# A change to a kernel

A Trainium2 kernel in raw Bass. Each change is traced through the code before it is run; then its result is given, and at the end why.

## The inputs

From the reference program:

~~~python
D_MODEL = 1024
BATCH = 1
SEQ = 1024
DEPTH = 2
N_MIXERS = 2
N_HY_LAYERS = (DEPTH + 1) // 2
N_AT_LAYERS = DEPTH // 2
HEAD_DIM = 64
D_MIX = D_MODEL
MEM_LEN = 256
MEM_HEADS = 4
D_MEM = MEM_HEADS * HEAD_DIM
D_MAIN = D_MIX - D_MEM
N_Q_HEADS = D_MAIN // HEAD_DIM
N_KV_HEADS = 4
GQA_GROUP = N_Q_HEADS // N_KV_HEADS
Q_BLOCK = 128
GRID_W = 64
ROPE_THETA = 10000.0
ROPE_AXIS_DIM = HEAD_DIM // 2
HY_ORDER = 2
HY_SHORT = 3
HY_BANDS = 16
HY_EMB = 1 + 2 * HY_BANDS
HY_FILT = 64
HY_DECAY_TARGET = 1e-2
HY_FAST_PCT = 0.3
HY_SLOW_PCT = 1.5
N_EXPERTS = 16
EC_CAPACITY_FACTOR = 2
EXPERT_FF = 768
NORM_EPS = 1e-6
D_IN_HY = 3 * D_MAIN + D_MEM
D_IN_AT = D_MAIN + 2 * N_KV_HEADS * HEAD_DIM + D_MEM
N_EVEN = (DEPTH + 1) // 2
N_ODD = DEPTH // 2
DN_ALPHA = (2.0 * DEPTH) ** 0.25
DN_BETA = (8.0 * DEPTH) ** -0.25
RNN_WIDTH = D_MODEL // 2
RNN_HEADS = 8
RNN_HEAD_DIM = RNN_WIDTH // RNN_HEADS
CONV_WIDTH = 4
RG_C = 8.0
MLA_HEADS = 8
MLA_NOPE = 64
MLA_ROPE = 32
MLA_V = 64
def setup_inputs(seed=0):
    out = dict(first_inputs(seed))
    for name, value in second_inputs(seed + 1).items():
        if name != "x":
            out[name + "_2"] = value
    return out
def setup_inputs(seed=0):
    import zlib
    import numpy as np
    out = dict(_drawn_inputs(seed))
    spreads = {}
    factors = {'ffn_norm_g': 2.925,
     'mem_norm_g': 8.0,
     'hy_filt_b1': 8.0,
     'hy_filt_b2': 8.0,
     'hy_filt_freq': 8.0,
     'at_q_norm_g': 8.0,
     'at_k_norm_g': 8.0,
     'ab_conv_b_2': 3.322,
     'ab_gate_a_b_2': 28.665,
     'ab_gate_x_b_2': 8.0,
     'mla_q_norm_2': 8.0,
     'mla_kv_norm_2': 8.0,
     'mla_w_uq_2': 2.734,
     'ssd_conv_b_2': 5.395,
     'ssd_norm_2': 2.978,
     'ssd_ln_b_2': 2.761}
    for name, (base, spread) in spreads.items():
        noise = np.random.default_rng([zlib.crc32(name.encode()), seed]).standard_normal(out[name].shape)
        drawn = base * np.exp(spread * noise) if base else spread * noise
        out[name] = __import__('jax').numpy.asarray(drawn.astype(out[name].dtype))
    for name, factor in factors.items():
        out[name] = (out[name] * factor).astype(out[name].dtype)
    return out
~~~

## The kernel

This version passes the check below. Parts that the changes do not touch are left out, as marked.

~~~python
import math
from contextlib import ExitStack
import numpy as np
import concourse.bass as bass
from concourse import mybir
from concourse.alu_op_type import AluOpType as ALU
ACT = mybir.ActivationFunctionType
AXL = mybir.AxisListType
F32 = mybir.dt.float32
U32 = mybir.dt.uint32
I32 = mybir.dt.int32
F32R = mybir.dt.float32r
T = 1024
D = 1024
NT = 8
# ... lines 16 to 20 left out
class Engine:
    def __init__(self, name):
        self.name, self.rows, self.sem, self.n, self.seen = name, [], None, 0, {}
    def wait(self, *waits):
        for w in flat(waits):
            if w is not None and self.seen.get(id(w[0]), 0) < w[1]:
                self.seen[id(w[0])] = w[1]
                self.rows.append(("wait", w[0], w[1]))
    def op(self, fn, *waits):
        self.wait(*waits)
        self.n += 1
        self.rows.append(("op", fn, self.sem, 1))
        return (self.sem, self.n)
# ... lines 34 to 36 left out
    def emit(self, eng):
        for r in self.rows:
            if r[0] == "wait":
                eng.wait_ge(r[1], r[2])
# ... lines 41 to 50 left out
class Slot:
    def __init__(self, ap, sem):
        self.ap, self.sem, self.n, self.free = ap, sem, 0, []
class Ring:
    def __init__(self, slots):
        self.slots, self.i = slots, 0
    def get(self):
        s = self.slots[self.i % len(self.slots)]
        self.i += 1
        return s
class Prog:
    def __init__(self, nc, ctx):
        self.nc, self.ctx = nc, ctx
        self.S, self.V, self.A, self.T, self.G = (Engine(n) for n in ("sync", "vector", "scalar", "tensor", "gpsimd"))
        self.engines = [self.S, self.V, self.A, self.T, self.G]
        self.dsems = {False: [], True: []}
        self.dcount = {}
        self.ps = ctx.enter_context(nc.psum_tensor("ps", [128, 8, 512], F32))
        self.names = 0
        self.stack = None
        self.phase_n = 0
        self.begin()
    def begin(self):
        ends = [(e.sem, e.n) for e in self.engines if e.sem is not None and e.n]
# ... lines 75 to 78 left out
        for e in self.engines:
            e.wait(ends)
            e.sem, e.n = self.ctx.enter_context(self.nc.semaphore(f"{e.name}{self.phase_n}")), 0
        self.phase_n += 1
        self.used = {False: 0, True: 0}
    def sb(self, shape, dt=F32, keep=False):
        self.names += 1
        return (self.ctx if keep else self.stack).enter_context(self.nc.sbuf_tensor(f"t{self.names}", shape, dt))
    def slot(self, ap):
        return Slot(ap, {})
    def ring(self, n, shape, dt=F32):
        return Ring([self.slot(self.sb(shape, dt)[:]) for _ in range(n)])
    def bank_ring(self, banks):
        out = []
        for b in banks:
            s = Slot(self.ps[:, b, :], None)
            out.append(s)
        return Ring(out)
    def dma(self, q, slot, out, in_, *waits, **kw):
        q.wait(*waits)
        sem, n = self.dma_sem(q, slot)
        q.rows.append(("op", lambda e: e.dma_start(out, in_, **kw), sem, 16))
        return (sem, n)
    def dma_sem(self, q, slot):
        soft = q is self.G
        if soft not in slot.sem:
            pool, i = self.dsems[soft], self.used[soft]
            self.used[soft] += 1
            if i == len(pool):
                pool.append(self.ctx.enter_context(self.nc.semaphore(f"dma{'p' if soft else 'h'}{i}")))
            slot.sem[soft] = pool[i]
        sem = slot.sem[soft]
        n = self.dcount.get(id(sem), (sem, 0))[1] + 16
        self.dcount[id(sem)] = (sem, n)
        return sem, n
    def load(self, slot, in_, out=None, q=None):
        return self.dma(q or self.S, slot, slot.ap if out is None else out, in_, slot.free)
    def const(self, shape, in_, dt=F32, keep=False):
        t = self.sb(shape, dt, keep)
        s = self.slot(t[:])
        return t, self.dma(self.S, s, t[:], in_, allow_slow_non_contiguous=True)
    def finish(self):
# ... lines 121 to 125 left out
        S, V, A, TT, G = self.S, self.V, self.A, self.T, self.G
# ... lines 127 to 141 left out
    def act(self, out, in_, func, *w, bias=0.0, scale=1.0, accum=None):
        if accum is None:
            return self.A.op(lambda e: e.activation(out, in_, func, bias=bias, scale=scale), *w)
        return self.A.op(lambda e: e.activation(out, in_, func, bias=bias, scale=scale, accum_out=accum), *w)
    def tt(self, out, a, b, op, *w, eng=None):
        return (eng or self.V).op(lambda e: e.tensor_tensor(out, a, b, op), *w)
    def ts(self, out, a, s1, op0, *w, s2=None, op1=None, eng=None):
        if op1 is None:
            return (eng or self.V).op(lambda e: e.tensor_scalar(out, a, s1, None, op0), *w)
        return (eng or self.V).op(lambda e: e.tensor_scalar(out, a, s1, s2, op0, op1), *w)
    def stt(self, out, a, s, b, op0, op1, *w):
        return self.V.op(lambda e: e.scalar_tensor_tensor(out=out, in0=a, scalar=s, in1=b, op0=op0, op1=op1), *w)
    def copy(self, out, in_, *w, eng=None):
        eng = eng or self.V
        if eng is self.A:
            return self.act(out, in_, ACT.Copy, *w)
        return eng.op(lambda e: e.tensor_copy(out, in_), *w)
    def recip(self, out, in_, *w):
        return self.V.op(lambda e: e.reciprocal(out, in_), *w)
    def mm(self, out, lhsT, rhs, start, stop, *w, sig=False):
        f = lambda e: e.matmul(out, lhsT, rhs, start=start, stop=stop)
        return self.T.op(f, *w) if sig else self.T.quiet(f, *w)
    def tr(self, out, in_, ident, *w, sig=False):
        f = lambda e: e.transpose(out, in_, ident)
        return self.T.op(f, *w) if sig else self.T.quiet(f, *w)
def wview(w):
    return w.rearrange("(k p) n -> p k n", p=128)
def bc(ap, shape):
    while len(ap.shape) < len(shape):
        ap = ap.unsqueeze(len(ap.shape))
    return ap.to_broadcast(shape)
def row_bc(ap, n):
    return ap.rearrange("(a n) -> a n", a=1).to_broadcast([128, n])
# ... lines 175 to 182 left out
def transpose_tile(P, C, x, out, banks, waits, g=None, gt=None):
    done = []
    for k4 in range(2):
        ps = banks.get()
        for j in range(4):
            k = k4 * 4 + j
            m = P.tr(ps.ap[:, j * 128:(j + 1) * 128], x[:, k * 128:(k + 1) * 128], C["ident"],
                     waits, C["ready"], ps.free, sig=(j == 3))
        o, pv = out[:, k4 * 4:k4 * 4 + 4, :], ps.ap.rearrange("p (k t) -> p k t", k=4)
# ... lines 192 to 195 left out
        ps.free = [ev]
        done += [m, ev]
    return done
def split(P, v, hi, lo, waits, free, eng=None):
    a = P.act(hi, v, ACT.Copy, waits, free)
    b = P.tt(lo, v, hi.bitcast(F32), ALU.subtract, a, waits, free, eng=eng)
    return [a, b]
# ... lines 203 to 205 left out
    return P.mm(out, A[1], B[0], False, stop, sig=sig)
class Pair:
    def __init__(self, hi, lo):
        self.hi, self.lo = hi, lo
    def __getitem__(self, k):
        return (self.hi[k], self.lo[k])
def pair(P, shape):
    return Pair(P.sb(shape, F32R)[:], P.sb(shape, F32R)[:])
class Weights:
    def __init__(self, P, K, width, nraw=3, nsplit=2, eng=None):
        self.P, self.eng = P, eng
        self.raw = P.ring(nraw, [128, K, width])
        self.out = Ring([Slot(pair(P, [128, K, width]), None) for _ in range(nsplit)])
        self.loaded = []
    def load(self, src):
        K, n = src.shape[1], src.shape[2]
        r = self.raw.get()
        self.loaded.append((r, K, n, self.P.load(r, src, out=r.ap[:, 0:K, 0:n])))
# ... lines 224 to 228 left out
        r.free = t
# ... lines 230 to 234 left out
    nxt = W.next()
# ... lines 236 to 242 left out
def norm_transpose(P, C, src, g, nt, out, keep_rows=None, row_g=None):
    xr = P.ring(nt, [128, D])
    vr = P.ring(2, [128, 8, 128])
    st = P.sb([128, 3, nt])
# ... lines 247 to 251 left out
    banks = P.bank_ring([0, 1, 2, 3])
    sb = row_stats(P, C, [x.ap for x in xs], loads, st, vr.slots[0].ap.rearrange("p k n -> p (k n)"), D, C["eps6"])
# ... lines 254 to 264 left out
        cols = slice(t * 128, (t + 1) * 128)
        v.free = split(P, v.ap, out.hi[:, :, cols], out.lo[:, :, cols], d, [], P.G if t % 2 else None)
        toks.append(v.free)
    return toks
def gemm_a(P, w, cols0, uT, ready, evac, W, banks, tcols=T):
    wv = wview(w)
    def body(i, blk, wt):
        for e in range(2):
            for half in range((tcols + 511) // 512):
                n = min(512, tcols - half * 512)
                ps = banks.get()
                for k in range(8):
                    m = mm3(P, ps.ap[:, 0:n], blk[:, k, e * 128:(e + 1) * 128], uT[:, k, half * 512:half * 512 + n],
                            k == 0, k == 7, wt, ready, ps.free, sig=(k == 7))
                ps.free = [evac(2 * i + e, half, ps.ap[:, 0:n], m)]
        return m
    each_block(W, [wv[:, :, c:c + 256] for c in cols0], body)
def gemm_b(P, w, cols0, uT, ready, evac, W, banks, nt=NT):
    wv = wview(w)
    def body(i, blk, wt):
        for t in range(nt):
            ps = banks.get()
            for k in range(8):
                m = mm3(P, ps.ap[:, 0:256], uT[:, k, t * 128:(t + 1) * 128], blk[:, k, 0:256],
                        k == 0, k == 7, wt, ready[t] if len(ready) == nt else ready, ps.free, sig=(k == 7))
            ps.free = [evac(i, t, ps.ap[:, 0:256], m)]
        return m
    each_block(W, [wv[:, :, c:c + 256] for c in cols0], body)
# ... lines 293 to 296 left out
    W = Weights(P, 4, 512)
# ... lines 298 to 325 left out
        y.free = [m]
# ... lines 327 to 329 left out
    done = None
    def run(on_done):
        nonlocal done
        done = on_done
# ... lines 334 to 336 left out
    C = {}
# ... lines 338 to 345 left out
    uT = pair(P, [128, 8, 256])
    ready = norm_transpose(P, C, mem, g, 2, uT)
    W = Weights(P, 8, 256)
    st = P.ring(2, [128, 256])
    banks = P.bank_ring([4, 5, 6, 7])
    for i in range(2):
        def ka(e, half, ps, m, i=i):
# ... lines 353 to 356 left out
        def va(ci, t, ps, m, i=i):
# ... lines 358 to 361 left out
        gemm_a(P, w_kv[i], [0], uT, ready, ka, W, banks, tcols=256)
        gemm_b(P, w_kv[i], [256], uT, ready, va, W, banks, nt=2)
def phase_hy_in(P, C, x, g, w_in, short_w, ucD, cqD):
    P.begin()
    uT = pair(P, [128, 8, T])
    sw, swt = P.const([128, 3, 18], short_w.rearrange("j (k p) -> p j k", p=128))
    ready = norm_transpose(P, C, x, g, NT, uT)
    W = Weights(P, 8, 256, eng=P.G)
    raw = P.ring(2, [128, T])
    outr = P.ring(2, [128, T])
    banks = P.bank_ring([4, 5, 6, 7])
# ... lines 373 to 397 left out
    return P.ts(x, x, 3.1415925, ALU.min, b, s2=-3.1415925, op1=ALU.max)
def phase_filters(P, C, w1, b1, w2, b2, w3, freq, featT, decay, cosF, sinF, KD, inv):
    P.begin()
    ft, t0 = P.const([33, T], featT)
    w1s, t1 = P.const([33, 64], w1)
    w2s, t2 = P.const([64, 64], w2)
    w3s, t3 = P.const([64, 3072], w3)
    fb, t4 = P.const([64, 1], freq.rearrange("(p a) -> p a", a=1))
    b1s, t5 = P.const([64, 1], b1.rearrange("(p a) -> p a", a=1))
    b2s, t6 = P.const([64, 1], b2.rearrange("(p a) -> p a", a=1))
    cs, t7 = P.const([128, 8, 512], wview(cosF))
    sn, t8 = P.const([128, 8, 512], wview(sinF))
    h = P.sb([64, 2, T])
    tmp = P.sb([64, T])
    ones = P.sb([128, 128])
    on = P.V.op(lambda e: e.memset(ones[:], 1.0))
    rdy = None
    for i, (wt, src, bs) in enumerate(((w1s, ft, b1s), (w2s, h[:, 0, :], b2s))):
        for half in range(2):
# ... lines 417 to 421 left out
        rdy = P.act(h[:, i, :], h[:, i, :], ACT.Sin, b)
    hs, hd = P.sb([128, 8, 768]), P.sb([128, 8, 768])
    dr = P.ring(2, [128, 768])
# ... lines 425 to 429 left out
        banks = P.bank_ring([0, 1, 2, 3, 4, 5])
# ... lines 431 to 472 left out
def dft_quad(P, quad, cs, sn, zc, zs, m4, hf, waits):
    ps = quad.get()
    cols = slice(hf * 384, hf * 384 + 384)
    for q, (tab, z) in enumerate(((cs, zc), (cs, zc), (sn, zs), (sn, zs))):
# ... lines 477 to 483 left out
    tmp = P.copy(out[:, 2, :], ps.ap[:, 1, :], m, free, eng=P.A)
# ... lines 485 to 489 left out
def phase_conv(P, C, ucD, KD, inv, skip, cosF, sinF, cosI, sinI, yD):
    P.begin()
    cs, t1 = P.const([128, 8, 512], wview(cosF))
    sn, t2 = P.const([128, 8, 512], wview(sinF))
    ci, t3 = P.const([128, 4, T], wview(cosI))
    si, t4 = P.const([128, 4, T], wview(sinI))
# ... lines 496 to 502 left out
    pr = P.sb([128, 4, 384])
    gr = P.ring(2, [128, T])
    zrdy = [P.dma(P.S, zs, z[:], ucD[1536:2304, :].rearrange("(k p) t -> p k t", p=128))]
    bfree, zt_free, yfree = [], [], []
    for o in range(2):
        banks = P.bank_ring([0, 1, 2, 3, 4, 5, 6, 7])
# ... lines 509 to 526 left out
        for m4 in range(4):
            for hf in range(2):
# ... lines 529 to 533 left out
                K = kk.ap
# ... lines 535 to 551 left out
        banks = P.bank_ring([0, 1, 2, 3, 4, 5, 6, 7])
# ... lines 553 to 597 left out
    rows, cols = np.repeat(np.arange(16), 64).astype(f4), np.tile(np.arange(64), 16).astype(f4)
# ... lines 599 to 611 left out
def phase_moe(P, C, hD, xnD, g, w_router, w_gate, w_up, w_down):
# ... lines 613 to 636 left out
    P.S.wait(loads)
    prefetch(0)
    xT = P.ring(2, [128, 8, 128])
    st = P.sb([128, 3, NT])
# ... lines 641 to 649 left out
    tb = P.bank_ring([0, 1])
    sb = row_stats(P, C, [x.ap for x in xs], loads, st, xT.slots[0].ap.rearrange("p k n -> p (k n)"), D, C["eps6"])
# ... lines 652 to 656 left out
        xt.free = [m]
# ... lines 658 to 661 left out
        sv = P.dma(P.G, x, xnD[t * 128:(t + 1) * 128, :], x.ap, b)
# ... lines 663 to 665 left out
        x.free = [sv] + ev
# ... lines 667 to 678 left out
    for t4 in range(2):
# ... lines 680 to 682 left out
    b, src = acts, affT
# ... lines 684 to 689 left out
        src = work
# ... lines 691 to 698 left out
    gu.free = [i1, i2]
    dn = Slot(None, None)
    last = {"scat": []}
    def indirect(slot, off, out, in_, scatter, *waits):
        P.G.wait(*waits)
        sem, n = P.dma_sem(P.G, slot)
# ... lines 705 to 709 left out
        P.G.rows.append(("op", f, sem, 16))
        return (sem, n)
# ... lines 712 to 714 left out
    def turn(x, xt, K, waits):
        ev = []
        for k4 in range(0, K, 4):
            nk = min(4, K - k4)
            ps = tb.get()
            for j in range(nk):
                m = P.tr(ps.ap[:, j * 128:(j + 1) * 128], x.ap[:, (k4 + j) * 128:(k4 + j + 1) * 128], C["ident"], waits,
                         ps.free, sig=(j == nk - 1))
            c = P.copy(xt.ap[:, k4:k4 + nk, :], ps.ap[:, 0:nk * 128].rearrange("p (k n) -> p k n", k=nk), m, xt.free,
                       eng=P.A if k4 else P.V)
            ps.free = [c]
            ev.append(c)
        x.free = [m]
        return ev
    def up(e, xt, ev):
        ms = []
# ... lines 731 to 739 left out
        xt.free = [m]
# ... lines 741 to 744 left out
        gu.free = [b]
        return h, b
    def down(e, h, b):
        ht = hidT.get()
        ev = turn(h, ht, 6, b)
        for hf in range(2):
# ... lines 751 to 756 left out
        ht.free = [m]
        y = big.get()
        b = P.act(y.ap.rearrange("p (a n) -> p a n", a=2), P.ps[:, 6:8, :], ACT.Copy, m, y.free, i2,
                  scale=gat[:, e:e + 1])
        dn.free = [b]
        y.free = [indirect(y, tok[:, e:e + 1], hD, y.ap, True, b, last["scat"])]
# ... lines 763 to 768 left out
    nxt = ready_x(0)
    prev = None
    for e in range(16):
# ... lines 772 to 775 left out
        if e + 1 < 16:
            nxt = ready_x(e + 1)
        if prev is not None:
            down(e - 1, *prev)
            prefetch(4 + 6 * e)
# ... lines 781 to 814 stand in the diff
        b = P.V.op(lambda e: e.reduce_max(st.ap[:, 0:1], s.ap[:, 0:n], AXL.X), m, st.free)
        b = P.ts(st.ap[:, 1:2], st.ap[:, 0:1], -self.scale, ALU.mult, b)
        p = self.pb.get()
        b = P.act(p.ap[:, 0:n], s.ap[:, 0:n], ACT.Exp, b, p.free, bias=st.ap[:, 1:2], scale=self.scale,
                  accum=st.ap[:, 2:3])
        s.free = [b]
        return p, st, b
# ... lines 822 to 977 stand in the diff
    P.begin()
    uT = pair(P, [128, 8, T])
    grow, gt = P.const([128, D], row_bc(gfin, D))
    cw, t1 = P.const([128, 4, 4], conv_w.rearrange("j (k p) -> p j k", p=128))
    cb, t2 = P.const([128, 4], col(conv_b))
    def keep(t, ap, b, x):
        return P.dma(P.G, x, xD[t * 128:(t + 1) * 128, :], ap, b)
    ready = norm_transpose(P, C, hD, None, NT, uT, keep_rows=keep, row_g=(grow[:], gt))
    W = Weights(P, 8, 256, nraw=2, eng=P.G)
    raw, outr = P.ring(1, [128, T]), P.ring(2, [128, T])
    st = P.ring(3, [128, 256])
    banks = P.bank_ring([4, 5, 6, 7])
    cur = {}
    def evac(e, half, ps, m):
# ... lines 992 to 1013 left out
    def evb(ci, t, ps, m):
        s = st.get()
        c = P.copy(s.ap, ps, m, s.free)
        lo = 96 * ci
        s.free = [P.dma(P.G, s, prD[t * 128:(t + 1) * 128, ci * 256:ci * 256 + 256 - lo], s.ap[:, lo:256], c)]
        return c
    gemm_b(P, w_in, [1536, 1696], uT, ready, evb, W, banks)
def causal_conv(P, o, r, w, bias, *waits):
    b = P.ts(o, r, w(3), ALU.mult, *waits, s2=bias, op1=ALU.add)
# ... lines 1023 to 1025 left out
def softplus(P, x, t1, t2, t3, *waits):
    b = P.act(t1, x, ACT.Abs, *waits)
# ... lines 1028 to 1039 left out
def phase_rnn(P, C, xrD, gD, wa, ba, wx, bx, lam, yD):
# ... lines 1041 to 1049 left out
    bb, t1 = P.const([128, 4], col(ba))
    bxs, t2 = P.const([128, 4], col(bx))
    lm, t3 = P.const([128, 4], col(lam))
# ... lines 1053 to 1056 left out
    xr, gr = P.ring(2, [128, T]), P.ring(2, [128, T])
    rr, ir, ar, hr = P.ring(2, [128, T]), P.ring(2, [128, T]), P.ring(2, [128, T]), P.ring(2, [128, T])
    banks = Ring([Slot(P.ps[:, i:i + 2, :].rearrange("p a n -> p (a n)"), None) for i in (0, 2, 4, 6)])
    for c in range(4):
# ... lines 1061 to 1065 left out
        for i, (dst, bias) in enumerate(((r, bb), (i_, bxs))):
# ... lines 1067 to 1074 left out
        e1 = P.act(a_.ap, r.ap, ACT.Exp, b, a_.free)
        e2 = P.act(r.ap, r.ap, ACT.Tanh, b, scale=-1.0)
# ... lines 1077 to 1080 left out
        x.free = [b]
        b = P.tt(r.ap, r.ap, i_.ap, ALU.mult, b)
        i_.free = [b]
        b = P.V.op(lambda en, o=h_.ap, d0=a_.ap, d1=r.ap: en.tensor_tensor_scan(o, d0, d1, 0.0, ALU.mult, ALU.add), b)
        r.free = [b]
        a_.free = [b]
        b = P.tt(h_.ap, h_.ap, g.ap, ALU.mult, b, gl)
        g.free = [b]
        h_.free = [P.dma(P.G, h_, yD[c * 128:(c + 1) * 128, :], h_.ap, b)]
def phase_mla(P, C, prD, gD, pos, invf, gq, gkv, w_uq, w_ukv, negU, yD):
# ... lines 1091 to 1097 stand in the diff
    uq, t3 = P.const([128, 2, 768], wview(w_uq))
    ukv, t4 = P.const([128, 1024], w_ukv)
    ifr, t5 = P.const([128, 16], row_bc(invf, 16))
    pi, t6 = P.const([128, 8], pos.rearrange("a (k p) -> p (a k)", p=128), dt=I32)
    pf = P.sb([128, 8])
    ang, cosT, sinT = P.sb([128, 8, 16]), P.sb([128, 8, 16]), P.sb([128, 8, 16])
    b = P.copy(pf[:], pi[:], t6)
    b = P.tt(ang[:], bc(pf[:], [128, 8, 16]), ifr[:].unsqueeze(1).to_broadcast([128, 8, 16]), ALU.mult, b, t5)
    b = sin_reduced(P, ang[:], cosT[:], b)
    s1 = P.act(sinT[:], ang[:], ACT.Sin, b)
    b = P.act(cosT[:], ang[:], ACT.Abs, s1)
    b = P.ts(cosT[:], cosT[:], -1.0, ALU.mult, b, s2=math.pi / 2, op1=ALU.add)
    s2 = P.act(cosT[:], cosT[:], ACT.Sin, b)
    pr = P.ring(2, [128, 416])
# ... lines 1112 to 1118 stand in the diff
    def rope(x, H, t, *w):
        x1, x2 = x[:, :, 0:16], x[:, :, 16:32]
        cv = cosT[:, t, :].unsqueeze(1).to_broadcast([128, H, 16])
        sv = sinT[:, t, :].unsqueeze(1).to_broadcast([128, H, 16])
        tv = [tmp[:, i, 0:H * 16].rearrange("p (h f) -> p h f", f=16) for i in range(4)]
        q = [P.tt(tv[i], s, c, ALU.mult, *w) for i, (s, c) in enumerate(((x1, cv), (x2, sv), (x2, cv), (x1, sv)))]
# ... lines 1125 to 1127 left out
    for t in range(NT):
        p = pr.get()
        a = P.load(p, prD[t * 128:(t + 1) * 128, :])
        for j, (c0, n, g) in enumerate(((0, 256, gqr), (256, 128, gkr))):
            b = P.act(junk[:, 0:n], p.ap[:, c0:c0 + n], ACT.Square, a, accum=st[:, t, 3 * j:3 * j + 1])
            b = P.act(st[:, t, 3 * j + 1:3 * j + 2], st[:, t, 3 * j:3 * j + 1], ACT.Sqrt, b, C["ready"], bias=C["eps6"],
                      scale=1.0 / n)
# ... lines 1135 to 1139 left out
        ps = banks.get()
# ... lines 1141 to 1144 left out
        ps.free = [e]
        q, k = qt_.get(), kf.get()
        ev = []
        for hf in range(2):
# ... lines 1149 to 1152 left out
            e1 = P.copy(q.ap[:, hf * 384:hf * 384 + 384], ps.ap[:, 0:384], m, q.free, eng=P.A)
            ps.free = [e1]
            ev.append(e1)
        k3 = k.ap.rearrange("p (h d) -> p h d", d=96)
        for hf in range(2):
            ps = banks.get()
# ... lines 1159 to 1165 stand in the diff
        p.free = [e3, m]
        b = rope(q.ap.rearrange("p (h d) -> p h d", d=96)[:, :, 64:96], 8, t, ev)
        for src, dst in ((q, qT), (k, kT)):
            for h4 in range(2):
                ps = banks.get()
                for j in range(4):
                    h = h4 * 4 + j
                    m = P.tr(ps.ap[0:96, j * 128:(j + 1) * 128], src.ap[:, h * 96:(h + 1) * 96], C["ident"], b, e3,
                             ps.free, sig=(j == 3))
                e4 = P.copy(dst[:, h4 * 4:h4 * 4 + 4, t * 128:(t + 1) * 128],
                            ps.ap[0:96, :].rearrange("p (k n) -> p k n", k=4), m, eng=P.A)
# ... lines 1177 to 1195 stand in the diff
    res = P.sb([128, NT, D])
    sl = [P.slot(res[:, t, :]) for t in range(NT)]
    rr = []
    for t, s in enumerate(sl):
        a = P.load(s, xD[t * 128:(t + 1) * 128, :])
        rr.append([P.act(s.ap, s.ap, ACT.Copy, a, scale=ALPHA)])
    grow, t1 = P.const([128, D], row_bc(g, D))
    brow, t2 = P.const([128, D], row_bc(b_, D))
    sr = P.ring(2, [128, D])
    st = P.sb([128, NT, 6])
# ... lines 1206 to 1217 left out
        s.free = [P.dma(P.G, s, dst[t * 128:(t + 1) * 128, :], s.ap, b)]
    run(norm)
def phase_ssd_in(P, C, xD, w_in, conv_w, conv_b, zD, xbcD, dtD):
    P.begin()
    uT = pair(P, [128, 8, T])
    vr = P.ring(2, [128, 8, 128])
    cw, t1 = P.const([128, 4, 24], conv_w.rearrange("j (k p) -> p j k", p=128))
    cb, t2 = P.const([128, 24], col(conv_b))
    xr = P.ring(4, [128, D])
    tb = P.bank_ring([0, 1, 2, 3])
    ready = []
    for t in range(NT):
# ... lines 1230 to 1232 left out
        x.free = transpose_tile(P, C, x.ap, v.ap, tb, [a, v.free])
        cols = slice(t * 128, (t + 1) * 128)
        v.free = split(P, v.ap, uT.hi[:, :, cols], uT.lo[:, :, cols], x.free, [], P.G if t % 2 else None)
        ready.append(v.free)
    W = Weights(P, 8, 256, eng=P.G)
    st = P.ring(4, [128, 256])
    raw, outr = P.ring(2, [128, T]), P.ring(3, [128, T])
    banks = P.bank_ring([4, 5, 6, 7])
    def evb(ci, t, ps, m):
        s = st.get()
        rows = slice(t * 128, (t + 1) * 128)
        c = P.act(s.ap, ps, ACT.Silu, m, s.free)
        s.free = [P.dma(P.G, s, zD[rows, ci * 256:ci * 256 + 256], s.ap, c)]
# ... lines 1246 to 1274 left out
def phase_ssd(P, C, zD, xbcD, dtD, dt_bias, a_log, d_skip, norm_w, tri, csD, yD):
    P.begin()
    dt, t1 = P.const([128, 8, 32], dtD.rearrange("(c p) h -> p c h", p=128))
    dbr, t2 = P.const([128, 32], row_bc(dt_bias, 32))
    ar, t3 = P.const([128, 32], row_bc(a_log, 32))
    dsk, t4 = P.const([128, 32], row_bc(d_skip, 32))
# ... lines 1281 to 1284 left out
    on = P.V.op(lambda e: e.memset(ones[:], 1.0))
# ... lines 1286 to 1293 left out
    cs, csl = P.sb([128, 8, 32]), P.sb([128, 8, 32])
# ... lines 1295 to 1330 left out
    def fetch(c):
# ... lines 1332 to 1334 left out
        P.S.wait(sto)
# ... lines 1336 to 1416 left out
    for c in range(8):
# ... lines 1418 to 1428 left out
        mo, ms, m, u1, o4, q = ends
# ... lines 1430 to 1435 left out
def build(nc, a, out):
    def scratch(name, shape):
        return nc.dram_tensor(name, shape, F32).ap()
    mkD, mvD = scratch("mkD", [2, 256, 256]), scratch("mvD", [2, 256, 256])
    ucD, cqD = scratch("ucD", [2304, T]), scratch("cqD", [256, T])
    KD = scratch("KD", [2, 4, 2, 128, 4, 384])
    yD, hD, xnD = scratch("yD", [D, T]), scratch("hD", [T, D]), scratch("xnD", [T, D])
    prD, xD, x5D = scratch("prD", [T, 1536]), scratch("xD", [T, D]), scratch("x5D", [T, D])
    xrD, gD, pr2D = scratch("xrD", [512, T]), scratch("gD", [D, T]), scratch("pr2D", [T, 416])
    zD, xbcD, dtD, csD, y2D = scratch("zD", [T, 2048]), scratch("xbcD", [3072, T]), scratch("dtD", [T, 32]), scratch("csD", [256, 128]), scratch("y2D", [2048, T])
    with ExitStack() as ctx:
# ... lines 1447 to 1449 left out
        mg, fg = a["mix_norm_g"], a["ffn_norm_g"]
        phase_mem(P, C, a["mem"][0], a["mem_norm_g"], a["w_mem_kv"], mkD, mvD)
        phase_filters(P, C, *[a["hy_filt_" + n][0] for n in ("w1", "b1", "w2", "b2", "w3", "freq")],
                      a["c_featT"], a["c_decay"], a["c_cosF"], a["c_sinF"], KD, inv)
        phase_hy_in(P, C, a["x"][0], mg[0], a["hy_w_in"][0], a["hy_short_w"][0], ucD, cqD)
        phase_conv(P, C, ucD, KD, inv, a["hy_skip"][0], a["c_cosF"], a["c_sinF"], a["c_cosI"], a["c_sinI"], yD)
# ... lines 1456 to 1463 stand in the diff
        phase_rnn(P, C, xrD, gD, a["ab_gate_a_w_2"][0], a["ab_gate_a_b_2"][0], a["ab_gate_x_w_2"][0],
                  a["ab_gate_x_b_2"][0], a["ab_lambda_2"][0], yD)
        phase_mla(P, C, pr2D, gD, a["positions_2"], a["c_invf"], a["mla_q_norm_2"][0], a["mla_kv_norm_2"][0],
                  a["mla_w_uq_2"][0], a["mla_w_ukv_2"][0], a["c_negU"], yD)
        phase_out_ln(P, C, yD, a["ab_w_out_2"][0], 8, xD, a["ab_ln_g_2"][0], a["ab_ln_b_2"][0], x5D)
        phase_ssd_in(P, C, x5D, a["ssd_w_in_2"][0], a["ssd_conv_w_2"][0], a["ssd_conv_b_2"][0], zD, xbcD, dtD)
# ... lines 1470 to 1486 left out
~~~

## The check

Each version is built for the chip and then run in the instruction-level simulator with its race detector on. The run must end, and the outputs must be finite and agree with the reference within bounds. A version can fail by a data race, a semaphore race, a deadlock, NaN or inf, wrong values, a read of memory that it has not written, or a refusal by the build. The simulator fills memory that was never written with NaN and refuses most reads of bytes that still belong to an earlier tile. The race detector takes semaphore waits and drains, with what follows from them, as order. Queue order serves between TensorE's matmuls and transposes, except in the row-tile case below; on another engine it does not order a compute instruction's write after an earlier compute instruction's read, whatever the distance. It also counts as data races, when nothing orders them, two engines on one PSUM bank and 32-partition quadrant, reads included; two matmuls from different row tiles of one tiling mode into one bank and quadrant; and two Pool instructions in which different Q7 cores both read or both write the same 16 partitions, the cores being counted from each operand's start partition. A wait on an engine's compute instruction covers its earlier compute instructions. Most reads of SBUF or PSUM bytes last written under another tensor's name are refused, padding included.

## Change 1, to the kernel above

~~~diff
--- before.py
+++ after.py
@@ -781,34 +781,40 @@
         prev = cur
     down(15, *prev)
 class Attn:
-    def __init__(self, P, C, scale, prdy, mask=None):
+    def __init__(self, P, C, scale, prdy, mask=None, npt=3, npb=4):
         self.P, self.C, self.scale, self.mask = P, C, scale, mask
         self.sc = Ring([Slot(P.ps[:, 0:2, :].rearrange("p a n -> p (a n)"), None),
                         Slot(P.ps[:, 2:4, :].rearrange("p a n -> p (a n)"), None)])
-        self.tb, self.ob = P.bank_ring([4, 5]), P.bank_ring([6, 7])
+        self.tb, self.ob = P.bank_ring([4, 5, 6]), P.bank_ring([7])
         for r in (self.sc, self.tb, self.ob):
             for s in r.slots:
                 s.free = list(prdy)
-        self.pb = P.ring(4, [128, T])
-        self.pt = P.ring(2, [128, 8, 512])
+        self.pb = P.ring(npb, [128, T])
+        self.pt = Ring([Slot(pair(P, [128, 8, 256]), None) for _ in range(npt)])
         self.st = P.ring(6, [128, 4])
-        self.alt = 0
-        self.queue = []
-    def step(self, item, lead=2):
-        self.queue.append(item)
-        while len(self.queue) > lead:
-            self.queue.pop(0)()
-    late = None
+        self.low = P.ring(2, [64, 256])
+        self.turns, self.late = [], None
+    def advance(self, lead):
+        while len(self.turns) >= lead and self.turns:
+            for f in self.turns.pop(0):
+                f()
+            if lead:
+                break
+        if self.late is not None:
+            self.late()
+            self.late = None
     def flush(self):
-        self.late()
-        while self.queue:
-            self.queue.pop(0)()
-    def scores(self, qT, kT, g, n, rdy):
+        self.advance(2)
+        self.advance(0)
+    def scores(self, terms, g, n, rdy):
         P = self.P
         s = self.sc.get()
         for c0 in range(0, n, 512):
             c1 = min(n, c0 + 512)
-            m = P.mm(s.ap[:, c0:c1], qT[:, g * 128:(g + 1) * 128], kT[:, c0:c1], True, True, rdy, s.free, sig=True)
+            c1 = max(c1, c0 + 256)
+            for i, (q, k) in enumerate(terms):
+                m = P.mm(s.ap[:, c0:c1], q[:, g * 128:(g + 1) * 128], k[:, c0:c1], i == 0, i == len(terms) - 1,
+                         rdy, s.free, sig=(i == len(terms) - 1))
         if self.mask is not None:
             m = P.tt(s.ap[:, n - 128:n], s.ap[:, n - 128:n], self.mask, ALU.add, m)
         st = self.st.get()
@@ -822,156 +828,191 @@
     def norm(self, p, st, b, n):
         P = self.P
         b = P.recip(st.ap[:, 3:4], st.ap[:, 2:3], b)
-        b = P.ts(p.ap[:, 0:n], p.ap[:, 0:n], st.ap[:, 3:4], ALU.mult, b)
+        b = P.ts(p.ap[:, 0:n], p.ap[:, 0:n], st.ap[:, 3:4], ALU.mult, b, eng=P.G)
         st.free = [b]
         return b
     def turn(self, p, b, n, qt, pt, ptd):
         P = self.P
+        cols = slice(qt * 128, (qt + 1) * 128)
         for j0 in range(0, n // 128, 4):
             nj = min(4, n // 128 - j0)
             ps = self.tb.get()
             for j in range(nj):
                 m = P.tr(ps.ap[:, j * 128:(j + 1) * 128], p.ap[:, (j0 + j) * 128:(j0 + j + 1) * 128], self.C["ident"],
                          b, ps.free, sig=(j == nj - 1))
-            self.alt = (self.alt + 1) % 4
-            c = P.copy(pt.ap[:, j0:j0 + nj, qt * 128:(qt + 1) * 128],
-                       ps.ap[:, 0:nj * 128].rearrange("p (k n) -> p k n", k=nj), m, pt.free,
-                       eng=P.A if self.alt else P.V)
-            ps.free = [c]
-            ptd.append(c)
+            ps.free = split(P, ps.ap[:, 0:nj * 128].rearrange("p (k n) -> p k n", k=nj), pt.ap.hi[:, j0:j0 + nj, cols],
+                            pt.ap.lo[:, j0:j0 + nj, cols], m, pt.free)
+            ptd += ps.free
         p.free = [m]
-    def values(self, pt, ptd, vrows, qg, nkb, out):
+    def values(self, pt, ptd, vs, qg, nkb, out):
         P = self.P
         o = self.ob.get()
         for j in range(nkb):
-            c0 = 0 if self.mask is None else max(0, j - qg * 4) * 128
-            m = P.mm(o.ap[0:64, c0:512], vrows(j), pt.ap[:, j, c0:512], j == 0, j == nkb - 1, ptd, o.free,
-                     sig=(j == nkb - 1))
+            c0 = 0 if self.mask is None else max(0, j - qg * 2) * 128
+            P.mm(o.ap[:, c0:256], vs(j), pt.ap.hi[:, j, c0:256], j == 0, False, ptd, o.free)
+            m = P.mm(o.ap[:, c0:256], vs(j), pt.ap.lo[:, j, c0:256], False, j == nkb - 1, sig=(j == nkb - 1))
         pt.free = [m]
-        o.free = [out(o.ap[0:64, :], m)]
-    def group(self, qT, kT, vrows, qg, nk, rdy, out):
+        low = self.low.get()
+        c = P.copy(low.ap, o.ap[64:128, 0:256], m, low.free, eng=P.A)
+        e = out(o.ap[0:64, 0:256], low.ap, [m, c])
+        low.free = [e]
+        o.free = [c, e]
+    def group(self, terms, vs, qg, nk, rdy, out):
         pt = self.pt.get()
         ptd = []
-        for qt in range(4):
-            g = qg * 4 + qt
+        for qt in range(2):
+            g = qg * 2 + qt
             n = (g + 1) * 128 if self.mask is not None else nk
-            p, s_, b = self.scores(qT, kT, g, n, rdy)
-            if self.late is not None:
-                self.late()
+            self.advance(2)
+            p, s_, b = self.scores(terms, g, n, rdy)
             box = []
             self.late = lambda p=p, s_=s_, b=b, n=n, box=box: box.append(self.norm(p, s_, b, n))
-            self.step(lambda qt=qt, n=n, p=p, box=box: self.turn(p, box[0], n, qt, pt, ptd))
-        nkb = nk // 128 if self.mask is None else qg * 4 + 4
-        self.step(lambda: self.values(pt, ptd, vrows, qg, nkb, out))
+            fs = [lambda qt=qt, n=n, p=p, box=box: self.turn(p, box[0], n, qt, pt, ptd)]
+            if qt == 1:
+                nkb = nk // 128 if self.mask is None else qg * 2 + 2
+                fs.append(lambda: self.values(pt, ptd, vs, qg, nkb, out))
+            self.turns.append(fs)
+def writer(P, ring, dst):
+    def out(ps, low, m):
+        s = ring.get()
+        e = P.tt(s.ap, ps, low, ALU.add, m, s.free)
+        s.free = [P.dma(P.S, s, dst, s.ap, e)]
+        return e
+    return out
 def phase_cross(P, C, cqD, mkD, mvD, yD):
     P.begin()
-    cq, a = P.const([128, 2, T], cqD.rearrange("(k p) t -> p k t", p=128))
-    mk, b = P.const([128, 2, 256], mkD.rearrange("(k p) t -> p k t", p=128))
+    by_head = lambda a: a.rearrange("(h p) t -> p h t", p=64)
+    cq, mk = P.sb([128, 4, T]), P.sb([128, 4, 256])
+    cs, ms = P.slot(cq[:]), P.slot(mk[:])
+    ld = []
+    for lo in (0, 64):
+        ld.append(P.dma(P.S, ms, mk[lo:lo + 64, :, :], by_head(mkD)))
+        ld.append(P.dma(P.S, cs, cq[lo:lo + 64, :, :], by_head(cqD)))
     mv, c = P.const([128, 2, 256], mvD.rearrange("(k p) t -> p k t", p=128))
-    st = P.ring(2, [64, 512])
+    ld = ld[2:]
+    cS = P.sb([128, 4, T], F32R)
+    mS = pair(P, [128, 4, 256])
+    vS = P.sb([128, 2, 4, 128], F32R)
+    rdy = split(P, mk[:], mS.hi, mS.lo, ld, [])
+    for j in range(2):
+        v4 = mv[:, j, :].rearrange("p (h d) -> p h d", d=64)
+        rdy += split(P, v4, vS[:, j, :, 0:64], vS[:, j, :, 64:128], c, [])
+    qr = []
+    for h in range(4):
+        a = P.copy(cS[:, h, :], cq[:, h, :], ld, eng=P.A)
+        b = P.tt(cS[64:128, h, :], cq[64:128, h, :], cS[64:128, h, :].bitcast(F32), ALU.subtract, a, eng=P.G)
+        qr.append([a, b])
+    st = P.ring(3, [64, 256])
     at = Attn(P, C, 0.125, [])
     for h in range(4):
-        for qg in range(2):
-            def out(ps, m, h=h, qg=qg):
-                s = st.get()
-                e = P.copy(s.ap, ps, m, s.free)
-                s.free = [P.dma(P.G, s, yD[768 + h * 64:832 + h * 64, qg * 512:qg * 512 + 512], s.ap, e)]
-                return e
-            lo = (h % 2) * 64
-            at.group(cq[lo:lo + 64, h // 2, :], mk[lo:lo + 64, h // 2, :], lambda j, h=h: mv[:, j, h * 64:h * 64 + 64],
-                     qg, 256, [a, b, c], out)
+        terms = [(cS[:, h, :], mS.hi[:, h, :]), (cS[:, h, :], mS.lo[:, h, :])]
+        for qg in range(4):
+            at.group(terms, lambda j, h=h: vS[:, j, h, :], qg, 256, [rdy, qr[h]],
+                     writer(P, st, yD[768 + h * 64:832 + h * 64, qg * 256:qg * 256 + 256]))
     at.flush()
-def rope_pairs(P, x, cos, sin, tmp, H, *w):
-    xa, xb = x[:, :, :, 0, :], x[:, :, :, 1, :]
-    t = [P.tt(tmp[i], src, tab, ALU.mult, *w) for i, (src, tab) in enumerate(((xa, cos), (xb, sin), (xa, sin), (xb, cos)))]
-    b = P.tt(xa, tmp[0], tmp[1], ALU.subtract, t)
-    return P.tt(xb, tmp[2], tmp[3], ALU.add, t, b)
-def phase_qkv_in(P, C, hD, g, w_in, prD):
+def phase_qkv_in(P, C, hD, g, w_in, prD, cqD):
     P.begin()
     uT = pair(P, [128, 8, T])
     ready = norm_transpose(P, C, hD, g, NT, uT)
     W = Weights(P, 8, 256)
-    st = P.ring(4, [128, 256])
+    st = P.ring(4, [128, 512])
     banks = P.bank_ring([4, 5, 6, 7])
     def evac(ci, t, ps, m):
         s = st.get()
-        e = P.copy(s.ap, ps, m, s.free)
-        s.free = [P.dma(P.G, s, prD[t * 128:(t + 1) * 128, ci * 256:ci * 256 + 256], s.ap, e)]
+        e = P.copy(s.ap[:, 0:256], ps, m, s.free)
+        s.free = [P.dma(P.S, s, prD[t * 128:(t + 1) * 128, ci * 256:ci * 256 + 256], s.ap[:, 0:256], e)]
         return e
-    gemm_b(P, w_in, range(0, 1536, 256), uT, ready, evac, W, banks)
-def phase_gqa(P, C, prD, qg_, kg_, ropec, ropes, mkD, mvD, yD):
+    def evac_t(e_, half, ps, m):
+        s = st.get()
+        e = P.copy(s.ap, ps, m, s.free, eng=P.A)
+        s.free = [P.dma(P.S, s, cqD[e_ * 128:(e_ + 1) * 128, half * 512:half * 512 + 512], s.ap, e)]
+        return e
+    gemm_b(P, w_in, range(0, 1280, 256), uT, ready, evac, W, banks)
+    gemm_a(P, w_in, [1280], uT, ready, evac_t, W, banks)
+def phase_gqa(P, C, prD, qg_, kg_, ropec, ropes, yD):
     P.begin()
-    qT = P.sb([128, 6, T])
-    kT = P.sb([128, 4, T])
-    cT = P.sb([128, 2, T])
-    v = P.sb([128, 8, 256])
-    gq, t1 = P.const([128, 64], row_bc(qg_, 64))
-    gk, t2 = P.const([128, 64], row_bc(kg_, 64))
-    mk, t3 = P.const([128, 2, 256], mkD.rearrange("(k p) t -> p k t", p=128))
-    mv, t4 = P.const([128, 2, 256], mvD.rearrange("(k p) t -> p k t", p=128))
-    gvb = [t1, t2]
-    pr = P.ring(2, [128, 1536])
-    cr, sr = P.ring(2, [128, 32]), P.ring(2, [128, 32])
+    qS = P.sb([128, 12, T], F32R)
+    kS = pair(P, [128, 4, T])
+    vS = P.sb([128, 8, 4, 128], F32R)
+    gains = P.sb([128, 16, 64])
+    g1, g2 = P.slot(gains[:, 0, :]), P.slot(gains[:, 12, :])
+    t1 = P.load(g1, row_bc(qg_, 64))
+    t2 = P.load(g2, row_bc(kg_, 64))
+    t1 = [P.copy(gains[:, 1:12, :], gains[:, 0:1, :].to_broadcast([128, 11, 64]), t1, eng=P.G),
+          P.copy(gains[:, 13:16, :], gains[:, 12:13, :].to_broadcast([128, 3, 64]), t2, eng=P.G)]
+    pr = P.ring(3, [128, 1280])
+    cr, sr = P.ring(3, [128, 32]), P.ring(3, [128, 32])
     sq = P.sb([128, 1024])
-    kd = P.sb([128, 4, 2, 64])
-    sts = P.sb([128, 3, 16])
+    dr = P.ring(2, [128, 16, 2, 64])
+    sts = P.ring(3, [128, 3, 16])
     tmp = P.sb([128, 4, 512])
     banks = P.bank_ring([0, 1, 2, 3, 4, 5, 6, 7])
     done = []
+    sqd = None
+    def head(t):
+        nonlocal sqd
+        p, c_, s_, st = pr.get(), cr.get(), sr.get(), sts.get()
+        rows = slice(t * 128, (t + 1) * 128)
+        a = [P.load(p, prD[rows, 0:1280]), P.load(c_, ropec[rows, :]), P.load(s_, ropes[rows, :])]
+        b = P.act(sq[:], p.ap[:, 0:1024], ACT.Square, a, sqd)
+        b = P.V.op(lambda e: e.tensor_reduce(st.ap[:, 0, :], sq[:].rearrange("p (h d) -> p h d", d=64), AXL.X, ALU.add),
+                   b, st.free)
+        sqd = b
+        b = P.act(st.ap[:, 1, :], st.ap[:, 0, :], ACT.Sqrt, b, C["ready"], bias=C["eps6"], scale=1.0 / 64)
+        return p, c_, s_, st, a, b
+    nxt = head(0)
     b = None
-    m = None
     for t in range(NT):
-        p, c_, s_ = pr.get(), cr.get(), sr.get()
         rows = slice(t * 128, (t + 1) * 128)
-        a = [P.load(p, prD[rows, :]), P.load(c_, ropec[rows, :]), P.load(s_, ropes[rows, :])]
+        p, c_, s_, st, a, sb_ = nxt
+        if t + 1 < NT:
+            nxt = head(t + 1)
         qk = p.ap[:, 0:1024].rearrange("p (h d) -> p h d", d=64)
-        b = P.act(sq[:], p.ap[:, 0:1024], ACT.Square, a, b)
-        b = P.V.op(lambda e: e.tensor_reduce(sts[:, 0, :], sq[:].rearrange("p (h d) -> p h d", d=64), AXL.X, ALU.add), b)
-        b = P.act(sts[:, 1, :], sts[:, 0, :], ACT.Sqrt, b, C["ready"], bias=C["eps6"], scale=1.0 / 64)
-        b = P.recip(sts[:, 2, :], sts[:, 1, :], b)
-        b = P.tt(qk, qk, bc(sts[:, 2, :], [128, 16, 64]), ALU.mult, b)
-        b1 = P.tt(qk[:, 0:12, :], qk[:, 0:12, :], gq[:].unsqueeze(1).to_broadcast([128, 12, 64]), ALU.mult, b, gvb)
-        b2 = P.tt(qk[:, 12:16, :], qk[:, 12:16, :], gk[:].unsqueeze(1).to_broadcast([128, 4, 64]), ALU.mult, b)
+        x = P.recip(st.ap[:, 2, :], st.ap[:, 1, :], sb_)
+        x = P.tt(qk, qk, bc(st.ap[:, 2, :], [128, 16, 64]), ALU.mult, x)
+        st.free = [x]
+        x = P.tt(qk, qk, gains[:], ALU.mult, x, t1)
+        v4 = p.ap[:, 1024:1280].rearrange("p (h d) -> p h d", d=64)
+        vc = split(P, v4, vS[:, t, :, 0:64], vS[:, t, :, 64:128], a, [])
         tv = [tmp[:, i, :].rearrange("p (h a f) -> p h a f", a=2, f=16) for i in range(4)]
         x5 = p.ap[:, 0:1024].rearrange("p (h a b f) -> p h a b f", a=2, b=2, f=16)
+        xa, xb = x5[:, :, :, 0, :], x5[:, :, :, 1, :]
         cv = c_.ap.rearrange("p (a f) -> p a f", a=2).unsqueeze(1).to_broadcast([128, 16, 2, 16])
         sv = s_.ap.rearrange("p (a f) -> p a f", a=2).unsqueeze(1).to_broadcast([128, 16, 2, 16])
-        b = rope_pairs(P, x5, cv, sv, tv, 16, b1, b2)
-        c_.free = [b]
-        s_.free = [b]
-        kc = P.copy(kd[:], qk[:, 12:16, :].unsqueeze(2).to_broadcast([128, 4, 2, 64]), b, m)
-        vc = P.copy(v[:, t, :], p.ap[:, 1024:1280], a, eng=P.A)
-        srcs = [(p.ap[:, j * 128:(j + 1) * 128], qT[:, j, rows]) for j in range(6)]
-        srcs += [(p.ap[:, 1280 + j * 128:1408 + j * 128], cT[:, j, rows]) for j in range(2)]
-        srcs += [(kd[:, j, :, :].rearrange("p a d -> p (a d)"), kT[:, j, rows]) for j in range(4)]
-        for src, dst in srcs:
+        d = dr.get()
+        d5 = d.ap[:, :, 0, :].rearrange("p h (a b f) -> p h a b f", a=2, b=2, f=16)
+        q1 = P.tt(tv[3], xb, cv, ALU.mult, x, b, eng=P.G)
+        q0 = [P.tt(tv[i], s, c, ALU.mult, x, b) for i, (s, c) in enumerate(((xa, cv), (xb, sv), (xa, sv)))]
+        b1 = P.tt(d5[:, :, :, 0, :], tv[0], tv[1], ALU.subtract, q0, d.free)
+        b2 = P.tt(d5[:, :, :, 1, :], tv[2], tv[3], ALU.add, q0, q1, d.free)
+        b = [b1, b2]
+        c_.free = [q0, q1]
+        s_.free = [q0, q1]
+        dc = P.copy(d.ap[:, :, 1, :], d.ap[:, :, 0, :], b, d.free, eng=P.G)
+        p.free = [q0, q1, vc]
+        for j in range(4):
             ps = banks.get()
-            m = P.tr(ps.ap[:, 0:128], src, C["ident"], b, kc, C["ready"], ps.free, sig=True)
-            e = P.copy(dst, ps.ap[:, 0:128], m, eng=P.A)
-            ps.free = [e]
-            done.append(e)
-        done += [vc]
-        p.free = [m, vc]
-    rdy = [done[-2], done[-1], t3, t4]
-    st = P.ring(3, [64, 512])
-    at = Attn(P, C, 0.125, [done[-2]])
-    def writer(row, qg):
-        def out(ps, m):
-            s = st.get()
-            e = P.copy(s.ap, ps, m, s.free)
-            s.free = [P.dma(P.G, s, yD[row:row + 64, qg * 512:qg * 512 + 512], s.ap, e)]
-            return e
-        return out
+            for i in range(4):
+                m = P.tr(ps.ap[:, i * 128:(i + 1) * 128], d.ap[:, 4 * j + i, :, :].rearrange("p a d -> p (a d)"),
+                         C["ident"], b, dc, C["ready"], ps.free, sig=(i == 3))
+            pv = ps.ap.rearrange("p (h t) -> p h t", h=4)
+            if j < 3:
+                q = qS[:, 4 * j:4 * j + 4, rows]
+                e = P.copy(q, pv, m, eng=P.A)
+                e = P.tt(q[64:128], pv[64:128], q[64:128].bitcast(F32), ALU.subtract, e)
+                ps.free = [e]
+            else:
+                ps.free = split(P, pv, kS.hi[:, :, rows], kS.lo[:, :, rows], m, [])
+        done = [ps.free, e, vc]
+        d.free = [m]
+    st = P.ring(3, [64, 256])
+    at = Attn(P, C, 0.125, done, npt=2)
     for h in range(12):
-        lo, kv = (h % 2) * 64, h // 3
-        for qg in range(2):
-            at.group(qT[lo:lo + 64, h // 2, :], kT[lo:lo + 64, kv, :], lambda j, kv=kv: v[:, j, kv * 64:kv * 64 + 64],
-                     qg, T, rdy, writer(h * 64, qg))
-    for h in range(4):
-        lo = (h % 2) * 64
-        for qg in range(2):
-            at.group(cT[lo:lo + 64, h // 2, :], mk[lo:lo + 64, h // 2, :], lambda j, h=h: mv[:, j, h * 64:h * 64 + 64],
-                     qg, 256, rdy, writer(768 + h * 64, qg))
+        kv = h // 3
+        terms = [(qS[:, h, :], kS.hi[:, kv, :]), (qS[:, h, :], kS.lo[:, kv, :])]
+        for qg in range(4):
+            at.group(terms, lambda j, kv=kv: vS[:, j, kv, :], qg, T, done,
+                     writer(P, st, yD[h * 64:h * 64 + 64, qg * 256:qg * 256 + 256]))
     at.flush()
 ALPHA = 4.0 ** 0.25
 def phase_ab_in(P, C, hD, gfin, w_in, conv_w, conv_b, xD, xrD, gD, prD):
@@ -1091,7 +1132,7 @@
     P.begin()
     qT = P.sb([96, 8, T])
     kT = P.sb([96, 8, T])
-    v = P.sb([128, 8, 512])
+    vS = P.sb([128, 8, 8, 128], F32R)
     mask, t0 = P.const([128, 128], negU)
     gqr, t1 = P.const([128, 256], row_bc(gq, 256))
     gkr, t2 = P.const([128, 128], row_bc(gkv, 128))
@@ -1112,7 +1153,7 @@
     junk = P.sb([128, 256])
     st = P.sb([128, 8, 8])
     cT = P.ring(2, [128, 3, 128])
-    qt_, kf = P.ring(2, [128, 768]), P.ring(2, [128, 768])
+    qt_, kf = P.ring(1, [128, 768]), P.ring(1, [128, 768])
     tmp = P.sb([128, 4, 128])
     banks = P.bank_ring([0, 1, 2, 3, 4, 5, 6, 7])
     done = []
@@ -1159,7 +1200,8 @@
             m = P.mm(ps.ap, c.ap[:, 2, :], ukv[:, hf * 512:hf * 512 + 512], True, True, e, t4, ps.free, sig=True)
             pv = ps.ap.rearrange("p (h d) -> p h d", d=128)
             e1 = P.copy(k3[:, hf * 4:hf * 4 + 4, 0:64], pv[:, :, 0:64], m, k.free)
-            e2 = P.copy(v[:, t, hf * 256:hf * 256 + 256].rearrange("p (h d) -> p h d", d=64), pv[:, :, 64:128], m, e1)
+            v4 = vS[:, t, hf * 4:hf * 4 + 4, :]
+            e2 = split(P, pv[:, :, 64:128], v4[:, :, 0:64], v4[:, :, 64:128], [m, e1], [])
             ps.free = [e2]
         c.free = [m]
         e3 = P.copy(k3[:, :, 64:96], p.ap[:, 384:416].unsqueeze(1).to_broadcast([128, 8, 32]), b, k.free)
@@ -1177,19 +1219,33 @@
                 ps.free = [e4]
             src.free = [m]
         done += [e4, b]
-    at = Attn(P, C, 96.0 ** -0.5, done[-2:], mask=mask[:])
-    rdy = done[-2:] + [t0]
-    gr = P.ring(3, [64, 512])
+    at = Attn(P, C, 96.0 ** -0.5, [done, e2], mask=mask[:], npt=2, npb=3)
+    rdy = [done, e2, t0]
+    qs = Ring([Slot(pair(P, [96, T]), None) for _ in range(2)])
+    ks = Ring([Slot(pair(P, [96, T]), None) for _ in range(2)])
+    gr = P.ring(3, [64, 256])
+    def operands(h):
+        q, k = qs.get(), ks.get()
+        return q, k, [split(P, src[:, h, :], o.ap.hi, o.ap.lo, rdy, o.free, P.G) for src, o in ((kT, k), (qT, q))]
+    def gated(h, qg):
+        cols = slice(qg * 256, qg * 256 + 256)
+        def out(ps, low, m):
+            s = gr.get()
+            l = P.load(s, gD[512 + h * 64:576 + h * 64, cols])
+            e = P.tt(low, ps, low, ALU.add, m)
+            e = P.tt(s.ap, low, s.ap, ALU.mult, e, l)
+            s.free = [P.dma(P.S, s, yD[512 + h * 64:576 + h * 64, cols], s.ap, e)]
+            return e
+        return out
+    nxt = operands(0)
     for h in range(8):
-        for qg in range(2):
-            def out(ps, m, h=h, qg=qg):
-                s = gr.get()
-                cols = slice(qg * 512, qg * 512 + 512)
-                l = P.load(s, gD[512 + h * 64:576 + h * 64, cols])
-                e = P.tt(s.ap, ps, s.ap, ALU.mult, m, l)
-                s.free = [P.dma(P.G, s, yD[512 + h * 64:576 + h * 64, cols], s.ap, e)]
-                return e
-            at.group(qT[:, h, :], kT[:, h, :], lambda j, h=h: v[:, j, h * 64:h * 64 + 64], qg, T, rdy, out)
+        q, k, o = nxt
+        if h + 1 < 8:
+            nxt = operands(h + 1)
+        terms = [(q.ap.hi, k.ap.hi), (q.ap.hi, k.ap.lo), (q.ap.lo, k.ap.hi)]
+        for qg in range(4):
+            at.group(terms, lambda j, h=h: vS[:, j, h, :], qg, T, [rdy, o], gated(h, qg))
+        q.free = k.free = [(P.T.sem, P.T.n)]
     at.flush()
 def phase_out_ln(P, C, yD, w, K, xD, g, b_, dst):
     P.begin()
@@ -1456,8 +1512,9 @@
         phase_cross(P, C, cqD, mkD[0], mvD[0], yD)
         phase_out(P, C, yD, a["w_out"][0], a["x"][0], hD)
         phase_moe(P, C, hD, xnD, fg[0], a["router_w"][0], a["exp_w_gate"][0], a["exp_w_up"][0], a["exp_w_down"][0])
-        phase_qkv_in(P, C, hD, mg[1], a["at_w_in"][0], prD)
-        phase_gqa(P, C, prD, a["at_q_norm_g"][0], a["at_k_norm_g"][0], a["c_ropec"], a["c_ropes"], mkD[1], mvD[1], yD)
+        phase_qkv_in(P, C, hD, mg[1], a["at_w_in"][0], prD, cqD)
+        phase_gqa(P, C, prD, a["at_q_norm_g"][0], a["at_k_norm_g"][0], a["c_ropec"], a["c_ropes"], yD)
+        phase_cross(P, C, cqD, mkD[1], mvD[1], yD)
         phase_out(P, C, yD, a["w_out"][1], hD, hD)
         phase_moe(P, C, hD, xnD, fg[1], a["router_w"][1], a["exp_w_gate"][1], a["exp_w_up"][1], a["exp_w_down"][1])
         phase_ab_in(P, C, hD, a["final_norm_g"], a["ab_w_in_2"][0], a["ab_conv_w_2"][0], a["ab_conv_b_2"][0], xD, xrD, gD, pr2D)
~~~

### Trace

1. Hunks in order.
- `Attn.__init__`: `tb` on banks 4-6, `ob` on bank 7, `pt` a ring of F32R pairs [128,8,256], new ring `low`.
- `advance`/`flush`: deferred turns.
- `scores`: several terms per group, `c1 >= c0+256`.
- `norm`: the scaling `ts` moves to Pool.
- `turn`, `values`, `group`, `writer`: hi/lo splits, 128-row output, stores on the sync queue.
- `phase_cross`: doubled loads on slots `cs`, `ms`; `cS`, `mS`, `vS`; a Pool `tt` on partitions 64:128.
- `phase_qkv_in`: writes `cqD`.
- `phase_gqa`: rewritten, rings of 3, Pool copies and one Pool `tt`.
- `phase_mla`: `vS`, rings of 1, `qs`, `ks`, `npt=2, npb=3`.
- `build`: a second `phase_cross`.

2. SBUF in `phase_mla`, bytes per partition. `qT`, `kT`, `vS` 98304; `mask`, `gqr`, `gkr` 2048; `uq`, `ukv` 10240; `ifr`, `pi`, `pf`, `ang`, `cosT`, `sinT` 1664; `pr` 3328; `junk`, `st` 1280; `cT` 3072; `qt_`, `kf` 6144; `tmp` 2048; `pb` 12288; `pt` 32768; `Attn.st` 96; `low` 2048; `qs`, `ks` 32768; `gr` 3072. Total 211168. The Trainium skill, "SBUF — State Buffer", gives about 208 KiB usable per partition, so about 1,600 bytes remain. The kept constants (`ident`, `eps6`, `inv`) are allocated in lines left out. The printed allocations fit. `phase_gqa` comes to about 197.5 KiB: `qS` 48, `kS` 32, `vS` 16, `pr` 15, `dr` 16, `tmp` 8, `pb` 16, `pt` 32, the rest about 14.5.

3. Operand legality. Pool touches `p`, `st`, `cq`, `cS`, `gains`, `tmp`, `d`, `pr`, `cr`, `qs`, `ks`, `qT`, `kT`: all SBUF. The splits whose source is PSUM (`turn`, `kS`, MLA `v4`) pass no `eng`, so the subtract runs on VectorE with one PSUM input. `P.tt(s.ap, ps, low, ...)` also has one PSUM input. In `scores`, n=128 gives columns 0:256, n=640 gives 0:512 and 512:768, n=1024 gives 0:512 and 512:1024: each inside one bank, and the key operand holds all T columns.

4. DMA semaphores in `phase_cross`. `ms` receives two loads (base+16, base+32), and so does `cs`. Can a wait meet the half count? `ld = ld[2:]` keeps only the +32 tokens, and all readers wait on `ld`. In `gated`, slot `s` now has load and store on one semaphore: load to 16, VectorE waits 16, the store waits `e` and brings 32, the next load waits `s.free` = 32. In `gated` only one DMA is in flight per slot.

5. Deferred order. Tile 0: scores, turns=[0]. Tile 1: `advance(2)` pops nothing, runs norm 0, scores 1. Tile 2: turn 0, norm 1, scores 2. Tile 3: turn 1 and values of group 0, norm 2. Tile i emits turn i-2 before its scores, so `box[0]` is filled, and with `npb=3` the slot of tile i-3 already has `p.free`. With `npt=2`, group 2's first turn follows group 0's values, and `pt.free` is read at that point. `flush` pops one turn, runs the last norm, then the rest. Every wait names an earlier emitted instruction, which rules out a cycle.

6. Bank 7 in `values`. The j=0 hi matmul starts the group over columns 0:256 after `o.free`. Masked, qg=3: nkb=8, j=7 gives c0=128; qt=0 wrote blocks 0..6 (n=896), qt=1 blocks 0..7, so no unwritten `pt` is read. ScalarE reads partitions 64:128 after `m`; VectorE waits `[m, c]`; `o.free = [c, e]`. In banks 4-6 the split's `tt` waits on its `act`, so two engines are never on one bank together.

7. Pool in `phase_cross`. The loop emits four Pool instructions, counts 1..4:
`P.tt(cS[64:128, h, :], cq[64:128, h, :], cS[64:128, h, :].bitcast(F32), ALU.subtract, a, eng=P.G)`.
All operands start at partition 64. Counting cores from the start partition, core 0 reads and writes partitions 64-79, core 1 80-95, core 2 96-111, core 3 112-127. Among these four the mapping is the same.
The fifth Pool instruction is the first norm:
`P.ts(p.ap[:, 0:n], p.ap[:, 0:n], st.ap[:, 3:4], ALU.mult, b, eng=P.G)`.
It starts at partition 0, so partitions 64-79 are read and written by core 4, 80-95 by core 5, and so on. Different cores read and write the same 16 partitions as instructions 1..4.

8. Is instruction 5 ordered after 2, 3 and 4? Its only wait is `b`, the VectorE `recip`. The chain back: `recip` waits on Exp; Exp waits on the VectorE `ts` and `p.free` (empty, `P.ring` slots start with none); `ts` on `reduce_max`; `reduce_max` on the score matmul and the empty `st.free`; the matmul on `[rdy, qr[0]]` and `s.free = []`. `qr[0] = [a, b]` carries Pool count 1 only. `rdy` holds ScalarE and VectorE tokens of the `mS` and `vS` splits, emitted before any Pool work. ScalarE's earlier copies wait on `ld` and `c` alone. TensorE first waits on Pool count 2 at head 1, eight tiles later, and on count 4 at head 3. The Trainium skill, "GPSIMD Engine Reference", warns that consecutive Pool instructions are no barrier between Q7 cores: a core starts the next instruction once its own share is done. Queue order therefore gives nothing. The h=1, 2, 3 subtracts and the first norm are an unordered pair with different cores on partitions 64-127, which the check counts as a data race. No wait in the printed program orders them on any schedule.

9. `phase_qkv_in` and `phase_gqa`. `cqD` is rewritten in a later phase than its first reader, behind `begin`. `gemm_a` at column 1280 writes rows 0:256 and all T columns. Square waits `sqd`; the reduce waits `st.free`; `head(t+1)` takes the slot of t-2, whose `p.free = [q0, q1, vc]` is set. `q1` waits `b` of the previous trip before rewriting `tv[3]`. Transposes wait `b, dc`, and `d.free = [m]` covers both. All Pool operands here start at partition 0. `done` holds the last `kS` split, the latest ScalarE and VectorE work on the banks.

10. `phase_mla`. `operands(h+1)` takes the slot of head h-1, freed by `(P.T.sem, P.T.n)`, which includes that head's last signalled score matmul. Pool splits on [96,T] start at partition 0, like the norms. With rings of 1, `src.free = [m]` is set in the same trip, and the printed copies wait `q.free` and `k.free`; part of the rope on `k` lies in lines left out.

11. Weighing. The printed allocations stay under the SBUF limit by about 1,600 bytes, with the kept constants unseen, so a refusal for space is possible but not shown. The semaphores, PSUM banks and deferred order close on printed waits. The Pool pair of steps 7 and 8 is unordered on every schedule and sits in the first `phase_cross`, the earliest changed phase that runs. The forecast is a data race between the `cS[64:128]` subtracts for h=1..3 and the first Pool norm.

Verdict before the run: it fails with a data race (chance of passing: 14 in 100).

### Result

The version failed with a data race.

~~~text
RaceCondition: Serialization hazard (Pool instruction with Q7 core 0 reading SBUF partitions 64-79 then Pool instruction with Q7 core 4 reading SBUF partitions 64-79): the earlier instruction is Pool instruction #74 and engine Pool is only synchronized with Pool instructions through #71 when the current instruction issues; two Q7 cores both reading, or both writing, the same 16 SBUF partitions at the same time can corrupt data and hang the Pool engine (seen on trn2 hardware). Make the Pool engine wait for the earlier instruction's completion before it issues the current one.
Earlier instruction:
I-32085 :  PL TensorTensor wait:S[scalar5]>=7 out=[dt.float32r@t85_set+265216:[[4096, 64], [1, 1024]]] in=[dt.float32@t82_set+265216:[[4096, 64], [1, 1024]], dt.float32@t85_set+265216:[[4096, 64], [1, 1024]]] op=AluOpType.subtract  update:S[gpsimd5]++1
Current instruction:
I-32087 :  PL TensorScalarPtr wait:S[vector5]>=6 out=[dt.float32@t92_set:[[1024, 128], [1, 256]]] in=[dt.float32@t92_set:[[1024, 128], [1, 256]], dt.float32@t102_set+3:[[4, 128], [1, 1]]] op0=AluOpType.mult reverse0=False op1=AluOpType.bypass reverse1=False apply_transpose=False is_tensor_scalar_addr=False is_scalar_tensor_tensor=False is_tensor_tensor_scan=False negate_second_output=False  update:S[gpsimd5]++1
~~~

## Trying a fix

Steps 7 and 8 found this. Earlier #74 is the h=3 `cS[64:128]` subtract (core 0, partitions 64-79); the current instruction is the first `norm` (core 4). Order through #71 is `qr[0]`. The first score matmul must wait for all of `qr`; the chain then reaches the norm.

~~~diff
--- before.py
+++ after.py
@@ -908,5 +908,5 @@
         terms = [(cS[:, h, :], mS.hi[:, h, :]), (cS[:, h, :], mS.lo[:, h, :])]
         for qg in range(4):
-            at.group(terms, lambda j, h=h: vS[:, j, h, :], qg, 256, [rdy, qr[h]],
+            at.group(terms, lambda j, h=h: vS[:, j, h, :], qg, 256, [rdy, qr],
                      writer(P, st, yD[768 + h * 64:832 + h * 64, qg * 256:qg * 256 + 256]))
     at.flush()
~~~

The first score matmul now waits for Pool count 4, and `reduce_max`, Exp, `recip` and the norm follow it, so every subtract is finished first. All four are emitted before `Attn` and wait only on loads and ScalarE copies, so no cycle arises. No space is added, and both calls of `phase_cross` are mended. The risk left is a hidden second fault in `phase_gqa` or `phase_mla`, such as a race or a value error; parts of `phase_mla` are left out. Chance of passing: 83 in 100.

The patched version passed the check.

The pass confirms that waiting for all of `qr` closes the reported pair and that no other fault shows in this check; the patched version was not run on a chip. The patch cures the fault and keeps the subtracts on Pool. It gives up the overlap of head 0's first scores with the subtracts of heads 1 to 3, since the wait sits on the matmul, earlier in the chain than the norm. Both calls of `phase_cross` share the line.

## Why change 1 failed

The rule comes from the check: Pool cores are counted from each operand's start partition, and in two unordered Pool instructions different cores may not both read, or both write, the same 16 partitions, even in different tensors. Before the change these lines had no such pair, because `phase_cross` gave Pool no compute work: `norm` scaled on VectorE and the subtracts did not exist. The Trainium skill, "GPSIMD Engine Reference", agrees that consecutive Pool instructions are no barrier.

The trace in hindsight. Steps 7 and 8 decided it.

Step 8 has one false sentence: "TensorE first waits on Pool count 2 at head 1, eight tiles later". `turn` for tile 0, emitted at tile 2, already waits on the first norm, count 5, which covers counts 2 to 4. That wait comes after the norm, so the finding stands.

Steps 2 and 10 rested in part on left-out lines. The patched version keeps those allocations and the rope, and its pass settles both for the check.

To carry over. When a change puts work on Pool, list the start partition of every operand of each Pool compute instruction in the phase. Where two reads, or two writes, of different instructions put different cores on the same 16 partitions, trace a semaphore chain from the last earlier one to the later one, even if they touch different tensors.
